# A change to a kernel

A Trainium2 kernel in raw Bass. Each change is traced through the code before it is run; then its result is given, and at the end why.

## The inputs

From the reference program:

~~~python
D_MODEL = 1024
BATCH = 1
SEQ = 256
DEPTH = 1
SSD_EXPAND = 2
SSD_D_INNER = SSD_EXPAND * D_MODEL
SSD_HEAD_DIM = 64
SSD_HEADS = SSD_D_INNER // SSD_HEAD_DIM
SSD_GROUPS = 4
SSD_HEADS_PER_GROUP = SSD_HEADS // SSD_GROUPS
SSD_STATE = 128
SSD_CONV = 4
SSD_CHUNK = 128
SSD_CONV_CH = SSD_D_INNER + 2 * SSD_GROUPS * SSD_STATE
SSD_DT_MIN = 0.001
SSD_DT_MAX = 0.1
DA_HEAD_DIM = 64
DA_HEADS = D_MODEL // (2 * DA_HEAD_DIM)
DA_V_DIM = 2 * DA_HEAD_DIM
DA_WIDTH = DA_HEADS * 2 * DA_HEAD_DIM
Q_BLOCK = 128
N_BRANCH = 2
D_FF = 2816
EPS = 1e-6
IN_SIZES = [SSD_D_INNER, SSD_CONV_CH, SSD_HEADS, DA_WIDTH, DA_WIDTH, DA_WIDTH, N_BRANCH * D_MODEL]
D_IN_PROJ = sum(IN_SIZES)
IN_SPLITS = np.cumsum(IN_SIZES)[:-1].tolist()
ROPE_THETA = 10000.0
BLOCK = 128
HEAD_DIM = 64
SWA_HEADS = 8
SWA_KV_HEADS = 2
SWA_GROUP = SWA_HEADS // SWA_KV_HEADS
WINDOW = 128
MLA_HEADS = 8
MLA_NOPE_DIM = 64
MLA_ROPE_DIM = 32
MLA_V_DIM = 64
MLA_QK_DIM = MLA_NOPE_DIM + MLA_ROPE_DIM
def setup_inputs(seed=0):
    out = dict(first_inputs(seed))
    for name, value in second_inputs(seed + 1).items():
        if name != "x":
            out[name + "_2"] = value
    return out
def setup_inputs(seed=0):
    import zlib
    import numpy as np
    out = dict(_drawn_inputs(seed))
    spreads = {}
    factors = {'gate_b': 8.0,
     'ssd_conv_b': 3.617,
     'ffn2_post_g': 3.24,
     'mix_norm_g_2': 8.0,
     'swa_sinks_2': 61.656,
     'q_norm_g_2': 8.0,
     'kv_norm_g_2': 8.0,
     'ffn_norm_g_2': 5.275,
     'final_norm_g_2': 8.237}
    for name, (base, spread) in spreads.items():
        noise = np.random.default_rng([zlib.crc32(name.encode()), seed]).standard_normal(out[name].shape)
        drawn = base * np.exp(spread * noise) if base else spread * noise
        out[name] = __import__('jax').numpy.asarray(drawn.astype(out[name].dtype))
    for name, factor in factors.items():
        out[name] = (out[name] * factor).astype(out[name].dtype)
    return out
~~~

## The kernel

This version passes the check below. Parts that the changes do not touch are left out, as marked.

~~~python
import math
from contextlib import ExitStack
import numpy as np
import concourse.bass as bass
from concourse import mybir
ALU = mybir.AluOpType
ACT = mybir.ActivationFunctionType
AX = mybir.AxisListType
F32 = mybir.dt.float32
F32R = mybir.dt.float32r
BF16 = mybir.dt.bfloat16
P = 128
D = 1024
KD = D // P
NT = 2
# ... lines 16 to 31 left out
RING = 5
UNIT = 2048
# ... lines 34 to 39 left out
U_FFN1 = 0
# ... lines 41 to 61 left out
U_END = U_FFN3 + len(FF)
# ... lines 63 to 75 left out
            [((SWA_HEADS + SWA_KV) * HD, SWA_KV * HD), (W_LAT + Q_RANK, KV_RANK + ROPE)]]
IN2_W = [sum(n for _, n in cols) for cols in IN2_COLS]
WIDTH = {U_XZ + 2: KD * SSD_HEADS}
WIDTH.update({U_IN2 + q: 4 * IN2_W[q // 2] for q in range(6)})
WIDTH.update({U_UQ + n: 3 * 384 for n in range(2)})
LOADS = [1] * U_END
# ... lines 82 to 87 stand in the diff
CHUNK = {}
for _u in (U_FFN1,):
    CHUNK[_u + FF_AT["a", 0]] = len(CHUNK)
CHUNK.update({U_XZ + m: len(CHUNK) + i for i, m in enumerate(
    m for m, (k, _, h) in enumerate(XZ) if k == "z" and h == 0)})
CHUNK.update({U_QKV + 8 + 2 * i: len(CHUNK) + i for i in range(2)})
# ... lines 94 to 97 left out
CHUNK.update({u: len(CHUNK) + i for i, u in enumerate(U_G2)})
CHUNK[U_FFN3 + FF_AT["a", 0]] = len(CHUNK)
PAIRS = [U_FFN1 + FF_AT["d", FF_STEPS - 2], U_DAW, U_DAW + 2, U_WOUT, U_WOUT + 2, U_FFN2 + FF_AT["d", FF_STEPS - 2],
         U_OSWA, U_OUT2, U_OUT2 + 2, U_FFN3 + FF_AT["d", FF_STEPS - 2]]
HALF = {u: n + 1 for n, u in enumerate(PAIRS)}
GC = {}
# ... lines 104 to 107 left out
N_COLS = _n
ROW = dict(dt_bias=0, a_log=32, skip=64, sinks=96)
N_ROWS = ROW["sinks"] + SWA_HEADS
def tables():
# ... lines 112 to 115 left out
    cols = dict(
# ... lines 117 to 133 left out
class Steps:
    def __init__(self, eng, sem):
        self.eng, self.sem, self.n = eng, sem, 0
    def inc(self, ins):
        self.n += 1
        ins.then_inc(self.sem, 1)
        return self.n
    def wait(self):
        self.eng.wait_ge(self.sem, self.n)
# ... lines 143 to 145 left out
def program(nc, w, out):
    with ExitStack() as ctx:
        def sb(name, shape, dt=F32):
            return ctx.enter_context(nc.sbuf_tensor(name, shape, dt))
        def sem(name):
            return ctx.enter_context(nc.semaphore(name))
        WL = sb("WL", [P, RING, UNIT], F32R)
        RAW = nc.alloc_sbuf_tensor_at("RAW", [P, RING, UNIT], F32, offset=nc.sbuf_base - 4 * RING * UNIT)
        WH = sb("WH", [P, RING, UNIT], F32R)
        H = sb("H", [P, NT, D])
        XN = sb("XN", [P, NT, D])
        XT = sb("XT", [P, KD, 2, TOK], F32R)
        XTH, XTL = XT[:, :, 0, :], XT[:, :, 1, :]
# ... lines 159 to 167 left out
        COLS = sb("COLS", [P, N_COLS])
# ... lines 169 to 173 left out
        SS = sb("SS", [P, 16])
        RS = sb("RS", [P, 16])
# ... lines 176 to 179 left out
        PS = [ACC[:, i, :] for i in range(4)]
        TOP = ctx.enter_context(nc.psum_tensor("TOP", [P, 4, 512], F32))
# ... lines 182 to 185 left out
        IDENT, UPTO, AFTER = tab("ident"), tab("upto"), tab("after")
# ... lines 187 to 214 left out
        def head_sm(q):
            n = 10 * (q % 3)
            return [SM[:, n + 2 * k:n + 2 * k + 2] for k in range(5)]
        GPRE = SCR[:, 2048:3072]
        BC = XN[:].rearrange("p t c -> p (t c)")
        SQT = GAIN[:, 0:1024].rearrange("p (j t) -> p j t", j=4)
# ... lines 221 to 227 stand in the diff
        gain_loaded, gpre_loaded, tile_half = map(sem, ("gain_loaded", "pre_gain_loaded", "first_tile_of_pair"))
        chunk_half = sem("chunk_half")
        act_steps, dve_steps, pool_steps = sem("act_steps"), sem("dve_steps"), sem("pool_steps")
        rstd_ok, xn_ok, xn_turned, xt_hi, xt_lo = map(sem, ("rstd_ok", "xn_ok", "xn_turned", "xt_hi", "xt_lo"))
        ident_loaded = sem("ident_loaded")
        kv_half = sem("kv_first_tile")
        gate0_kept = sem("gate0_kept")
        branch_half = sem("branch_half")
        h_turned = sem("hidden_turned")
        gate_ok, h_ready, hT_hi, hT_lo = map(sem, ("gate_ok", "hidden_ready", "hidden_hi", "hidden_lo"))
        rs_turned, rsb_ok = sem("row_factors_turned"), sem("row_factors_spread")
        low_kept, gate_sum, gate_scaled, gate_silu, up_sum, hidden_ok = map(
            sem, ("low_parts_kept", "gate_sums", "gate_scaled", "gate_silu", "up_sums", "hidden_products"))
        y_sq, y_rs, h_done = map(sem, ("y_squares", "y_rstd", "h_done"))
        out_ok, out_act, out_gained = sem("out_ok"), sem("out_scaled_by_act"), sem("out_gained")
        end_half, last_half = sem("last_unit_first_columns"), sem("last_rows_halves")
        conv_1, conv_done, conv_silu, x_turned, x_kept = map(
            sem, ("conv_first_tap", "conv_done", "conv_silu", "x_turned", "x_kept"))
        dt_raw, z_kept, qkv_kept = map(sem, ("dt_raw", "z_kept", "qkv_kept"))
        cum_kept, cum_stored, cum_spread = sem("cum_rows_kept"), sem("cum_rows_stored"), [
            sem(f"cum_rows_spread{n}") for n in range(2)]
        dt_abs, dt_exp, a_ok, cums, cums_exp, cum_cols = map(
            sem, ("dt_abs", "dt_exp", "a_ok", "cums", "cums_exp", "cum_columns"))
        ssd_cb, ssd_cbm, ssd_e, ssd_m, xdec_ok, ssd_y, ssd_st = map(
            sem, ("ssd_cb", "ssd_cb_masked", "ssd_decay", "ssd_mix", "ssd_xdec", "ssd_y", "ssd_state"))
        state_ok, skip_ok, y_read, y_gated, y_rms, ys_ok = map(
            sem, ("state_ok", "skip_ok", "y_read", "y_gated", "y_rms", "ys_ok"))
        k_turned, k_hi, k_lo = map(sem, ("k_turned", "k_hi", "k_lo"))
        lam_dot, lam_exp, lam_ok = map(sem, ("lam_dot", "lam_exp", "lam_ok"))
        scores, s_ready, p_exp, attn_ok, p_turned, p_kept, pv, o_kept, o_sq, o_rs, o_ok = map(
            sem, ("scores", "scores_masked", "probs", "attn_ok", "probs_turned", "probs_kept", "pv", "o_kept",
                  "o_squares", "o_rstd", "o_ok"))
        g_logit, gates_ok, merged, acc_read = map(sem, ("gate_logits", "gates_ok", "merged", "acc_read"))
        proj_kept, lat_rs, lat_ok, lat_turned, lat_hi, lat_lo, q_kept, kv_kept = map(
            sem, ("proj_kept", "lat_rstd", "lat_ok", "lat_turned", "lat_hi", "lat_lo", "q_kept", "kv_kept"))
        swa_roped, kdup_ok, swa_turned, swa_kept, mla_roped, kcat_ok, g2_kept, mla_turned, mla_kept = map(
            sem, ("swa_roped", "kdup_ok", "swa_turned", "swa_kept", "mla_roped", "kcat_ok", "gate2_kept",
                  "mla_turned", "mla_kept"))
        sc2, s2_ready, p2_exp, p2_turned, p2_kept, pv2, o2_kept, den_ok = map(
            sem, ("scores2", "scores2_masked", "probs2", "probs2_turned", "probs2_kept", "pv2", "o2_kept",
                  "denominators2"))
        post_no = {0: 0, 1: 1, 2: 2}
        def half_of(n):
            return slice((n % 2) * 512, (n % 2 + 1) * 512)
        def beside(r):
            return 2 if r in (2, 4, 6, 8) else 1
        def g2_bank(n, t):
            return (2, 0, 2, 0)[n] + t
        def gate_unit(n):
            return U_GATE + 2 * n - 2 if n else U_GATE0
        def gate_bank(n, t):
            return ((4, 0), (4, 5), (6, 7), (4, 5))[n][t]
        def in2_bank(n, t):
            return ((4, 5), (0, 1), (4, 5))[n][t]
        def q_bank(n):
            return 5 - n % 2 if n else 0
        def v_bank(n, t):
# ... lines 285 to 289 left out
        def _(sp):
            def load(c, src, wide, at=0, total=None):
                s = slot(c)
                rows = src.shape[0] // P
                total = total or wide
                if c >= RING:
                    sp.wait_ge(w_used, c - RING + 1)
                sp.dma_start(RAW[:, s, 0:rows * total].rearrange("p (k c) -> p k c", c=total)[:, :, at:at + wide],
                             src.rearrange("(k p) c -> p k c", p=P)).then_inc(raw[s], 16)
            def half_load(c, h, src, ranges):
                at, total = 0, sum(n for _, n in ranges)
                for c0, n in ranges:
                    load(c, src[512 * h:512 * (h + 1), c0:c0 + n], n, at, total)
                    at += n
            def gate_up(c, h, j, gate, up):
                for n, src in enumerate((gate, up)):
# ... lines 306 to 319 stand in the diff
                        sp.dma_start(ROWS[:], w["rows"].partition_broadcast(P)).then_inc(loaded, 16)
            def cols_units(u0, src, c0, n, wide=256):
                for j in range(n):
                    load(u0 + j, src[:, c0 + wide * j:c0 + wide * (j + 1)], wide)
            def chunk_units(u0, src, c0, n):
                for j in range(n):
                    half_load(u0 + j, j % 2, src, [(c0 + 512 * (j // 2), 512)])
            def rows_units(u0, src, n):
# ... lines 328 to 336 stand in the diff
                    half_load(U_XZ + m, h, w["w_in"], [(512 * n, 512)])
                else:
                    c0, wide = (C_DT, SSD_HEADS) if kind == "dt" else (C_XBC + 256 * n, 256)
                    load(U_XZ + m, w["w_in"][:, c0:c0 + wide], wide)
            cols_units(U_QKV, w["w_in"], C_Q, 8)
            chunk_units(U_QKV + 8, w["w_in"], C_Q + 2 * D, 4)
# ... lines 343 to 359 left out
            sp.wait_ge(out_ok, 1)
            sp.dma_start(x_out[:, 0, :], XN[:, 0, :]).then_inc(stored, 16)
            sp.wait_ge(out_ok, 2)
            sp.dma_start(x_out[:, 1, 512:1024], XN[:, 1, 512:1024]).then_inc(stored, 16)
            sp.wait_ge(out_act, 1)
            sp.dma_start(x_out[:, 1, 0:512], XN[:, 1, 0:512]).then_inc(stored, 16)
            sp.wait_ge(stored, 48)
        @block.scalar
        def _(act):
            own = Steps(act, act_steps)
            splits = iter(range(U_END))
            def split_hi():
                c = next(splits, None)
                if c is None:
                    return
                s, n = slot(c), WIDTH.get(c, UNIT)
                act.wait_ge(raw[s], 16 * LANDED[c])
                nc.scalar.activation(WH[:, s, 0:n], RAW[:, s, 0:n], ACT.Copy).then_inc(w_hi, 1)
            def rsqrt(dst, src, n, signal, eps_scale=1.0 / D):
                own.wait()
                own.link(nc.scalar.activation(dst, src, ACT.Ln, scale=eps_scale, bias=EPS))
                nc.scalar.activation(dst, dst, ACT.Exp, scale=-0.5).then_inc(signal, 1)
                act.wait_ge(signal, n)
            def ln_exp():
                nc.scalar.preload_act_table_set("natural_log_exp_and_others")
            def h_rstd(n, t):
# ... lines 386 to 392 stand in the diff
                own.link(nc.scalar.activation(RS[:, t:t + 1], SS[:, t:t + 1], ACT.Ln, scale=1.0 / D, bias=EPS))
                nc.scalar.activation(RS[:, t:t + 1], RS[:, t:t + 1], ACT.Exp, scale=-0.5).then_inc(rstd_ok, 1)
            def xn_hi(n, t):
                for q in range(2):
                    act.wait_ge(xn_turned, 4 * n + 2 * t + q + 1)
                    nc.scalar.activation(XTH[:, 4 * q:4 * q + 4, t * P:(t + 1) * P],
                                         PS[6 + q][:].rearrange("p (k c) -> p k c", k=4), ACT.Copy).then_inc(xt_hi, 1)
            def chunk_tile(a, b, t):
                act.wait_ge(w_used, b + 1) if t else act.wait_ge(chunk_half, CHUNK[a] + 1)
            def ffn(f, u0):
                n0 = FF_STEPS * f
                def low_parts(j, n):
                    act.wait_ge(w_used, u0 + FF_AT["gu"[n], j] + 1)
# ... lines 406 to 408 left out
                    nc.scalar.activation(LOW[n], TOP[:, bank:bank + 2, TOK:2 * TOK], ACT.Copy).then_inc(low_kept, 1)
# ... lines 410 to 412 left out
                def hidden_hi(j):
                    act.wait_ge(hidden_ok, (FF_STEPS - 1) * f + j)
                    if j == FF_STEPS - 1:
                        nc.scalar.activation(LASTH, US.rearrange("p (k c) -> p k c", k=4), ACT.Copy).then_inc(hT_hi, 1)
                    else:
                        nc.scalar.activation(KTH[:, half_of(j)], US, ACT.Copy).then_inc(hT_hi, 1)
                c = u0 + FF_AT["a", 0]
                for t in range(NT):
                    chunk_tile(c, c + 1, t)
                    act.wait_ge(rstd_ok, 4 * f + t + 1)
                    nc.scalar.activation(SG[:, t, :], PS[4 + t][:, 0:256], ACT.Silu,
                                         scale=RS[:, t:t + 1]).then_inc(gate_ok, 1)
# ... lines 425 to 431 stand in the diff
                    split_hi()
                    gate(j)
                    low_parts(j, 1)
                    if j < FF_STEPS - 2:
                        split_hi()
                    if j == FF_STEPS - 1:
                        split_hi()
                    hidden_hi(j)
                split_hi()
            def y_rstd(m, unit, t, half):
                act.wait_ge(w_used, unit + 1) if t else act.wait_ge(tile_half, HALF[unit - 1])
                own.wait()
                nc.scalar.activation(XN[:, t, :], ACC[:, 2 * t:2 * t + 2, :].rearrange("p b c -> p (b c)"),
# ... lines 445 to 481 left out
            def kt_hi(n, prev_unit, scale=1.0):
                act.wait_ge(k_turned, n + 1)
                act.wait_ge(w_used, prev_unit)
                nc.scalar.activation(KTH[:, half_of(n)], PS[7][:], ACT.Copy, scale=scale).then_inc(k_hi, 1)
            def products(n0, u0, n, scale=1.0, turned=False):
                for j in range(n):
                    if j or not turned:
                        if j == 2:
                            act.wait_ge(tile_half, HALF[u0])
                        kt_hi(n0 + j, u0 + j - 1, scale)
                    if n0 + j in (12, 20):
                        ln_exp()
                    if n0 == 8:
                        if j:
                            split_hi()
                    elif j == 1:
                        split_hi()
                        split_hi()
# ... lines 500 to 528 stand in the diff
                for t in range(NT):
                    chunk_tile(a, b, t)
                    nc.scalar.activation(BUF2[:, t, n * 512:(n + 1) * 512], PS[4 + t][:], ACT.Silu).then_inc(z_kept, 1)
            for m, (kind, n, h) in enumerate(XZ):
                c = U_XZ + m
                if kind == "x":
# ... lines 535 to 537 left out
                    for f in range(2):
                        j = 2 * n + f
                        tap = GC["conv_w"] + 3 * XBC_TILES + j
                        ins = nc.scalar.activation(CONV[:, f * TOK:(f + 1) * TOK],
                                                   PS[n % 2][:, f * TOK:(f + 1) * TOK], ACT.Identity,
                                                   scale=COLS[:, tap:tap + 1],
# ... lines 544 to 553 left out
                elif kind == "z":
# ... lines 555 to 560 left out
                    if (n, h) == (1, 1):
                        act.wait_ge(cums, 1)
                        nc.scalar.activation(CUMT[:], PS[3][0:2 * SSD_HEADS, P:2 * P], ACT.Copy).then_inc(cum_kept, 1)
# ... lines 564 to 576 left out
            def qkv(u):
                n = u - U_QKV
                split_hi()
                if n == 13:
                    for t in range(NT):
                        chunk_tile(U_GATE0, U_GATE0 + 1, t)
                        nc.scalar.activation(BUF1[:, t, 0:512], PS[gate_bank(0, t)][:], ACT.Copy).then_inc(gate0_kept, 1)
                elif n == 12:
                    pass
                elif n < 8:
                    act.wait_ge(w_used, u + 1)
                    nc.scalar.activation(QK[:, 2 * (n % 4):2 * (n % 4) + 2, n // 4, :],
                                         PS[q_bank(n)][:].rearrange("p (f t) -> p f t", f=2),
                                         ACT.Copy).then_inc(qkv_kept, 1)
                elif n % 2:
                    for t in range(NT):
                        chunk_tile(u - 1, u, t)
                        nc.scalar.activation(V[:, t, (n - 9) * 256:(n - 7) * 256], PS[v_bank(n // 2 - 4, t)][:],
                                             ACT.Copy).then_inc(qkv_kept, 1)
            qkv(U_QKV)
            u = U_QKV + 1
            for r in range(9):
                if r < 8:
# ... lines 600 to 606 left out
                    nc.scalar.activation(E, E, ACT.Exp, scale=-1.0).then_inc(ssd_e, 1)
                if r:
                    n = r - 1
                    if n % 2 == 0:
                        act.wait_ge(ssd_st, n + 1)
                        nc.scalar.activation(STATE, PS[6][:], ACT.Copy).then_inc(state_ok, 1)
# ... lines 613 to 621 left out
            for h in range(9):
                if h:
                    act.wait_ge(p_turned, h)
                    nc.scalar.activation(PT, PS[6][:, 0:384], ACT.Copy).then_inc(p_kept, 1)
# ... lines 626 to 665 left out
            def latent_squares(c0, rank, ss):
                for t in range(NT):
                    own.inc(nc.scalar.activation(V[:, t, 0:rank], PROJ[:, t, c0:c0 + rank], ACT.Square,
                                                 scale=rank ** -0.5, accum_out=SS[:, ss + t:ss + t + 1]))
            def latent_hi(name, banks, last):
                for j, (bank, k) in enumerate(banks):
                    ins = nc.scalar.activation(KTH[:, j * TOK:(j + 1) * TOK], PS[bank][:, k * TOK:(k + 1) * TOK], ACT.Copy,
                                               scale=COLS[:, GC[name] + j:GC[name] + j + 1])
                    if j in last:
                        ins.then_inc(lat_hi, 1)
            def uq_keep(n):
                act.wait_ge(w_used, U_UQ + n + 1)
                for t in range(NT):
                    nc.scalar.activation(QM[:, t, 4 * n:4 * n + 4, :].rearrange("p h c -> p (h c)"),
                                         PS[2 - 2 * n + t][:, 0:384], ACT.Copy).then_inc(q_kept, 1)
            def swa_keep(r):
                act.wait_ge(swa_turned, r + 1)
                dst = GAIN[:, r * 512:(r + 1) * 512]
                nc.scalar.activation(dst, PS[(6, 7, 6)[r]][:], ACT.Copy).then_inc(swa_kept, 1)
            def g2_keep(n):
                for t in range(NT):
                    chunk_tile(U_G2[n], U_G2[n] + 1, t)
                    nc.scalar.activation(BUF2[:, t, n * 512:(n + 1) * 512], PS[g2_bank(n, t)][:], ACT.Tanh,
                                         scale=0.5).then_inc(g2_kept, 1)
            def kv_keep(t):
                act.wait_ge(w_used, U_UKV + 1) if t else act.wait_ge(kv_half, 1)
                for h in range(2):
                    nc.scalar.activation(V[:, t, h * 512:(h + 1) * 512], PS[2 * t + h][:], ACT.Copy).then_inc(kv_kept, 1)
            for q in range(6):
                if q % 2:
                    for t in range(NT):
                        chunk_tile(U_IN2 + q - 1, U_IN2 + q, t)
                        nc.scalar.activation(PROJ[:, t, q // 2 * 512:q // 2 * 512 + IN2_W[q // 2]],
                                             PS[in2_bank(q // 2, t)][:, 0:IN2_W[q // 2]], ACT.Copy).then_inc(proj_kept, 1)
# ... lines 700 to 736 left out
            for q in range(18):
                if 7 <= q <= 14:
                    r = q - 7
                    act.wait_ge(mla_turned, r + 1)
                    nc.scalar.activation(QK[0:MLA_QK, r, :, :], PS[7][0:MLA_QK, :].rearrange("p (a t) -> p a t", a=2),
                                         ACT.Copy).then_inc(mla_kept, 1)
# ... lines 743 to 766 left out
                if 1 <= q <= 16:
# ... lines 768 to 770 left out
                    nc.scalar.activation(PT2[(q - 1) % 2], PS[5][:, 0:384], ACT.Copy).then_inc(p2_kept, 1)
# ... lines 772 to 785 left out
            nc.scalar.activation(RS[:, 1:2], RS[:, 1:2], ACT.Exp, scale=-0.5).then_inc(rstd_ok, 1)
            act.wait_ge(rstd_ok, NT * 6)
            act.wait_ge(out_gained, 1)
            nc.scalar.activation(XN[:, 1, 0:512], XN[:, 1, 0:512], ACT.Copy, scale=RS[:, 1:2]).then_inc(out_act, 1)
        @block.gpsimd
        def _(pool):
# ... lines 792 to 834 left out
            pool.wait_ge(xn_ok, 8)
# ... lines 836 to 847 left out
        def _(dve):
            own = Steps(dve, dve_steps)
            tt, ts, stt = nc.vector.tensor_tensor, nc.vector.tensor_scalar, nc.vector.scalar_tensor_tensor
            splits = iter(range(U_END))
            def split_lo():
                c = next(splits, None)
                if c is None:
                    return
                s, n = slot(c), WIDTH.get(c, UNIT)
                dve.wait_ge(w_hi, c + 1)
                tt(WL[:, s, 0:n], RAW[:, s, 0:n], WH[:, s, 0:n].bitcast(F32), ALU.subtract).then_inc(w_lo, 1)
            def xn(n, t):
# ... lines 860 to 864 left out
                for q in range(2):
# ... lines 866 to 870 left out
                    ins.then_inc(xn_ok, 1)
            def xn_lo(n, t):
                for q in range(2):
                    dve.wait_ge(xt_hi, 4 * n + 2 * t + q + 1)
                    a = (slice(None), slice(4 * q, 4 * q + 4), slice(t * P, (t + 1) * P))
                    tt(XTL[a], PS[6 + q][:].rearrange("p (k c) -> p k c", k=4), XTH[a].bitcast(F32),
                       ALU.subtract).then_inc(xt_lo, 1)
            def ffn(f, u0):
# ... lines 879 to 888 left out
                def hidden_lo(j):
                    dve.wait_ge(hT_hi, n0 + j + 1)
                    if j == FF_STEPS - 1:
                        tt(LASTL, US.rearrange("p (k c) -> p k c", k=4), LASTH.bitcast(F32),
                           ALU.subtract).then_inc(hT_lo, 1)
                    else:
                        tt(KTL[:, half_of(j)], US, KTH[:, half_of(j)].bitcast(F32), ALU.subtract).then_inc(hT_lo, 1)
                for t in range(NT):
                    dve.wait_ge(gate_ok, 2 * f + t + 1)
                    stt(HS[:, t, :], PS[4 + t][:, 256:512], RS[:, t:t + 1], SG[:, t, :], ALU.mult,
                        ALU.mult).then_inc(h_ready, 1)
                split_lo()
                dve.wait_ge(hT_hi, n0 + 1)
# ... lines 902 to 908 stand in the diff
                    dve.wait_ge(hidden_ok, (FF_STEPS - 1) * f + j - 1) if j > 1 else dve.wait_ge(h_ready, NT * (f + 1))
                    sums(j, 0, GS)
                    by_row(GS).then_inc(gate_scaled, 1)
                    split_lo()
                    dve.wait_ge(gate_silu, (FF_STEPS - 1) * f + j)
# ... lines 914 to 918 left out
                    if j < FF_STEPS - 2:
                        split_lo()
                    if j == FF_STEPS - 1:
                        split_lo()
# ... lines 923 to 935 left out
            def residual_normed(m, t):
# ... lines 937 to 939 left out
                for q in range(2):
# ... lines 941 to 947 left out
                    tt(XN[:, t, a], H[:, t, a], GPRE[:, a], ALU.mult).then_inc(xn_ok, 1)
# ... lines 949 to 987 left out
            def kt_lo(n, scale=None):
# ... lines 989 to 991 left out
                else:
                    ins = stt(KTL[:, half_of(n)], PS[7][:], scale, KTH[:, half_of(n)].bitcast(F32), ALU.mult, ALU.subtract)
                ins.then_inc(k_lo, 1)
            def chunk_tile(a, b, t):
                dve.wait_ge(w_used, b + 1) if t else dve.wait_ge(chunk_half, CHUNK[a] + 1)
            def products(n0, u0, n, scale=None, turned=False):
                for j in range(n):
                    if j or not turned:
                        kt_lo(n0 + j, scale)
                    if n0 == 8:
                        if 0 < j < n - 1:
                            split_lo()
                    elif j != 2:
                        split_lo()
# ... lines 1006 to 1031 stand in the diff
            dve.wait_ge(tab_loaded, 16)
            own.link(ts(SUBLN, SUBLN, 1.0 - LAM_INIT, None, ALU.mult))
            boundary(0, U_FFN1 + len(FF) - 1, 1)
            def x_keep(m):
                dve.wait_ge(x_turned, m + 1)
                nc.vector.tensor_copy(
                    BUF1[:, :, m * 256:(m + 1) * 256].rearrange("p t (f c) -> p f t c", f=2),
                    PS[6 + m % 2][:].rearrange("p (f t c) -> p f t c", f=2, t=NT)).then_inc(x_kept, 1)
            def step_sizes(c):
# ... lines 1041 to 1045 left out
                stt(DT[:, 1, :], DT[:, 0, :], -1.0, DT[:, 0, :], ALU.mult, ALU.min).then_inc(dt_abs, 1)
# ... lines 1047 to 1104 left out
            for r in range(9):
# ... lines 1106 to 1135 left out
                if r:
                    dve.wait_ge(y_rms, r)
                    stt(zs, Y, RS[:, 4:5], GAIN[:, g0(n) * GW:(g0(n) + 1) * GW], ALU.mult, ALU.mult).then_inc(ys_ok, 1)
# ... lines 1139 to 1191 left out
            def first_merge(gates, b, signal):
                t, cols = b // 2, slice((b % 2) * 512, (b % 2 + 1) * 512)
                tt(V[:, t, cols], PS[b][:], gates[:, t, cols], ALU.mult).then_inc(signal, 1)
# ... lines 1195 to 1221 left out
            for n in range(4):
# ... lines 1223 to 1226 left out
                cols = slice(n * 512, (n + 1) * 512)
# ... lines 1228 to 1299 left out
            def branch_merge(t):
                dve.wait_ge(g2_kept, 4)
                dve.wait_ge(w_used, U_OSWA + 2) if t else dve.wait_ge(tile_half, HALF[U_OSWA])
                for h in range(2):
                    a = BUF2[:, t, h * 512:(h + 1) * 512]
                    stt(a, a, 1.0, PS[2 * t + h][:], ALU.add, ALU.mult).then_inc(acc_read, 1)
# ... lines 1306 to 1368 left out
            stt(XN[:, 0, :], H[:, 0, :], RS[:, 0:1], GAIN[:, 0:D], ALU.mult, ALU.mult).then_inc(out_ok, 1)
            for h in range(2):
                dve.wait_ge(w_used, U_END) if h else dve.wait_ge(end_half, 1)
                a = slice(h * 512, (h + 1) * 512)
                tt(H[:, 1, a], PS[2 + h][:], H[:, 1, a], ALU.add).then_inc(last_half, 1)
                dve.wait_ge(last_half, h + 1)
                tt(XN[:, 1, a], H[:, 1, a], GAIN[:, a], ALU.mult).then_inc(out_gained, 1)
            dve.wait_ge(rstd_ok, NT * 6)
            dve.wait_ge(out_gained, 2)
            ts(XN[:, 1, 512:1024], XN[:, 1, 512:1024], RS[:, 1:2], None, ALU.mult).then_inc(out_ok, 1)
        @block.tensor
        def _(pe):
            mm = nc.tensor.matmul
            def turn_normed(n, t, q):
# ... lines 1383 to 1389 stand in the diff
                for k in range(4):
                    j = 4 * q + k
                    ins = nc.tensor.transpose(PS[6 + q][:, k * P:(k + 1) * P], src[:, t, j * P:(j + 1) * P], IDENT)
                ins.then_inc(xn_turned, 1)
            def first_tile(n):
                turn_normed(n, 0, 0)
                turn_normed(n, 0, 1)
            def norm(n, c, beside=None):
                pe.wait_ge(w_lo, c + 1)
                pe.wait_ge(xt_hi, 4 * n + 1)
                ps = PS[4][:, 0:chunk_width(c)]
                for k in range(4):
                    mm(ps, x_hi(k, 0), w_part(WH, c, k), start=k == 0, stop=False)
                    mm(ps, x_hi(k, 0), w_part(WL, c, k), start=False, stop=False)
                pe.wait_ge(xt_lo, 4 * n + 1)
                for k in range(4):
                    mm(ps, x_lo(k, 0), w_part(WH, c, k), start=False, stop=False)
                pe.wait_ge(w_lo, c + 2)
                pe.wait_ge(xt_lo, 4 * n + 2)
                if beside:
                    half(c + 1, 1, 0, 4).then_inc(chunk_half, 1)
                    pe.wait_ge(w_lo, c + 3)
# ... lines 1412 to 1414 left out
                else:
# ... lines 1416 to 1418 left out
                    half(c + 1, 1, 0, 4, range(ks, 4)).then_inc(chunk_half, 1)
                turn_normed(n, 1, 1)
                pe.wait_ge(xt_lo, 4 * n + 3)
                half(c, 0, 1, 5).then_inc(w_used, 1)
                pe.wait_ge(xt_lo, 4 * n + 4)
# ... lines 1424 to 1429 left out
            def x_hi(k, t):
                return XTH[:, k, t * P:(t + 1) * P]
            def x_lo(k, t):
                return XTL[:, k, t * P:(t + 1) * P]
            def half(c, h, t, bank, ks=range(4)):
                for k in ks:
                    ins = parts(PS[bank][:, 0:chunk_width(c)], x_hi(4 * h + k, t), x_lo(4 * h + k, t),
                                w_part(WH, c, k), w_part(WL, c, k), h == 0 and k == 0, h == 1 and k == 3)
                return ins
            def first_half(c, banks, free=None):
                pe.wait_ge(w_lo, c + 1)
# ... lines 1441 to 1445 left out
            def second_half(c, banks):
                pe.wait_ge(w_lo, c + 1)
                half(c, 1, 0, banks[0]).then_inc(chunk_half, 1)
# ... lines 1449 to 1453 left out
            def channels(c, bank):
                s = slot(c)
                pe.wait_ge(w_lo, c + 1)
# ... lines 1457 to 1479 left out
            def rows(c, first, last, banks=0, half=0, by_tile=None, tile_free=None):
                pe.wait_ge(w_lo, c + 1)
# ... lines 1482 to 1491 left out
            def ffn(f, u0, then=None):
                n0 = FF_STEPS * f
                def block(c, b, bank):
                    pe.wait_ge(w_lo, c + 1)
# ... lines 1496 to 1501 left out
                def turn_hidden():
                    pe.wait_ge(h_ready, 2 * f + 2)
                    for k in range(2):
                        for t in range(NT):
                            ins = nc.tensor.transpose(PS[3][:, k * TOK + t * P:k * TOK + (t + 1) * P],
                                                      HS[:, t, k * P:(k + 1) * P], IDENT)
                    ins.then_inc(h_turned, 1)
                    pe.wait_ge(rstd_ok, 4 * f + 2)
                    for t in range(NT):
                        ins = nc.tensor.transpose(PS[2][:, t * P:(t + 1) * P], RS[:, t:t + 1].to_broadcast([P, P]), IDENT)
                    ins.then_inc(rs_turned, 1)
                def down(j):
                    pe.wait_ge(hT_lo, n0 + j + 1)
                    if j == 0:
                        pe.wait_ge(rsb_ok, f + 1)
                    rows(u0 + FF_AT["d", j], j == 0, False, half=j % 2)
                for j in range(1, FF_STEPS):
                    c = u0 + FF_AT["g", j]
# ... lines 1520 to 1528 stand in the diff
                    block(c + 1, 1, 5).then_inc(w_used, 1)
                    if j < FF_STEPS - 2:
                        down(j - 1)
                s = FF_STEPS - 3
                for t in range(NT):
                    for n in range(3):
                        c = u0 + FF_AT["d", s + n]
                        pe.wait_ge(w_lo, c + 1)
                        pe.wait_ge(hT_lo, n0 + s + n + 1)
                        half_at = 2 if n == 2 else (s + n) % 2
                        if t and n == 2 and f == 2:
                            for h in range(2):
                                for k in range(2):
                                    ws = slice(k * D + h * 512, k * D + (h + 1) * 512)
# ... lines 1543 to 1561 left out
            def pair_rows(u, i, t, half, first, last, then=None):
                c = u + i
                pe.wait_ge(w_lo, c + 1)
# ... lines 1565 to 1577 left out
            def by_pairs(n0, u0, src, ready=None, turned=False, then=None, next_norm=None):
# ... lines 1579 to 1584 left out
                for s in range(4):
                    pe.wait_ge(k_lo, n0 + s + 1)
                    pair_rows(u0 + s // 2 * 2, 0, s % 2, (n0 + s) % 2, s < 2, False)
# ... lines 1588 to 1591 left out
                    pair_rows(u0 + s // 2 * 2, 1, s % 2, (n0 + s) % 2, False, s >= 2, next_norm if s == 3 else None)
            def turn_rows(n, src, k0):
                if n:
                    pe.wait_ge(k_lo, n)
                for k in range(2):
                    for t in range(NT):
                        ins = nc.tensor.transpose(PS[7][:, k * TOK + t * P:k * TOK + (t + 1) * P],
                                                  src[:, t, (k0 + k) * P:(k0 + k + 1) * P], IDENT)
# ... lines 1600 to 1618 stand in the diff
            def turn_x(n):
                pe.wait_ge(conv_silu, n + 1)
                if n >= 2:
                    pe.wait_ge(x_kept, n - 1)
                for f in range(2):
                    for t in range(NT):
                        ins = nc.tensor.transpose(PS[6 + n % 2][:, f * TOK + t * P:f * TOK + (t + 1) * P],
                                                  XSIL[:, f * TOK + t * P:f * TOK + (t + 1) * P], IDENT)
                ins.then_inc(x_turned, 1)
            for m, (kind, n, h) in enumerate(XZ):
                c = U_XZ + m
                if kind == "x":
# ... lines 1631 to 1637 left out
                elif kind == "dt":
                    narrow(c, 1, SSD_HEADS, 1, range(KD)).then_inc(w_used, 1)
# ... lines 1640 to 1711 left out
            for h in range(9):
                if h == 8:
                    pe.wait_ge(s_ready, 8)
                    pe.wait_ge(w_lo, gate_unit(1) + 1)
# ... lines 1716 to 1767 left out
            by_pairs(8, U_DAW, XN, ready=lambda s: pe.wait_ge(o_ok, s + 1), turned=True, then=first_merged)
# ... lines 1769 to 1779 left out
            def up_queries(n):
                c = U_UQ + n
                pe.wait_ge(w_lo, c + 1)
# ... lines 1783 to 1801 left out
            def g2_piece(n, h, t):
                c = U_G2[n] + h
                pe.wait_ge(w_lo, c + 1)
# ... lines 1805 to 1807 left out
                elif h:
                    ins.then_inc(chunk_half, 1)
            def kv_piece(t):
                c = U_UKV
                pe.wait_ge(w_lo, c + 1)
# ... lines 1813 to 1819 left out
            def mla_piece(n, t, first_out=False):
                c = U_OMLA + n
                pe.wait_ge(w_lo, c + 1)
# ... lines 1823 to 1888 left out
            def cover(q):
# ... lines 1890 to 1937 left out
                else:
                    pe.wait_ge(k_lo, 19)
                    pe.wait_ge(acc_read, 8)
                    pe.wait_ge(w_lo, U_OMLA + 1)
# ... lines 1942 to 1981 left out
def kernel(**inputs):
# ... lines 1983 to 1987 left out
    cols = [tiles(v[k][0]) for k in ("ffn1_pre_g", "q_norm_g_2", "kv_norm_g_2", "da_subln_g", "ssd_conv_b")]
# ... lines 1989 to 2005 left out
~~~

## The check

Each version is built for the chip and then run in the instruction-level simulator with its race detector on. The run must end, and the outputs must be finite and agree with the reference within bounds. A version can fail by a data race, a semaphore race, a deadlock, NaN or inf, wrong values, a read of memory that it has not written, or a refusal by the build. The simulator fills memory that was never written with NaN and refuses most reads of bytes that still belong to an earlier tile. The race detector takes semaphore waits and drains, with what follows from them, as order. Queue order serves between TensorE's matmuls and transposes, except in the row-tile case below; on another engine it does not order a compute instruction's write after an earlier compute instruction's read, whatever the distance. It also counts as data races, when nothing orders them, two engines on one PSUM bank and 32-partition quadrant, reads included; two matmuls from different row tiles of one tiling mode into one bank and quadrant; and two Pool instructions in which different Q7 cores both read or both write the same 16 partitions, the cores being counted from each operand's start partition. A wait on an engine's compute instruction covers its earlier compute instructions. Most reads of SBUF or PSUM bytes last written under another tensor's name are refused, padding included.

## Change 1, to the kernel above

~~~diff
--- before.py
+++ after.py
@@ -82,6 +82,7 @@
 for _u in (U_FFN1, U_FFN2, U_FFN3):
     for (_k, _j), _n in FF_AT.items():
         LOADS[_u + _n] = 2 if _k in "ab" else 1
+LOADS[0] = LOADS[1] = 0
 for _q in range(6):
     LOADS[U_IN2 + _q] = len(IN2_COLS[_q // 2])
 LANDED = [sum(LOADS[_u % RING:_u + 1:RING]) for _u in range(U_END)]
@@ -221,7 +222,11 @@
         SKT = GAIN[:, 1024:1536].rearrange("p (j t) -> p j t", j=2)
         raw = [sem(f"weights_loaded{i}") for i in range(RING)]
         w_hi, w_lo, w_used = sem("weights_hi"), sem("weights_lo"), sem("weights_used")
-        x_loaded = [sem(f"x_loaded{t}") for t in range(NT)]
+        x_loaded = [[sem("x_loaded0_first"), sem("x_loaded0_second")], [sem("x_loaded1")]]
+        first_loaded = [sem(f"first_unit_loaded{k}") for k in range(4)]
+        second_loaded = [sem(f"second_unit_loaded{h}") for h in range(2)]
+        second_hi, second_lo, x_first = sem("second_unit_hi"), sem("second_unit_lo"), sem("first_rows_hi")
+        x_first_lo = sem("first_rows_lo")
         loaded, tab_loaded, stored = sem("loaded"), sem("tables_loaded"), sem("stored")
         lam_loaded = sem("lam_loaded")
         first_hi, first_lo = sem("first_unit_hi"), sem("first_unit_lo")
@@ -306,14 +311,14 @@
                     load(c, src[512 * h:512 * (h + 1), j * 256:(j + 1) * 256], 256, n * 256, 512)
             def ffn_loads(u0, gate, up, down):
                 for n, (kind, j) in enumerate(FF):
-                    if kind == "d":
+                    if u0 == U_FFN1 and n < 2:
+                        pass
+                    elif kind == "d":
                         load(u0 + n, down[j * 256:(j + 1) * 256, :], D)
                     elif kind in "gu":
                         load(u0 + n, (gate if kind == "g" else up)[:, j * 256:(j + 1) * 256], 256)
                     else:
                         gate_up(u0 + n, "ab".index(kind), j, gate, up)
-                    if u0 == U_FFN1 and n == 0:
-                        sp.dma_start(H[:, 1, :], x_in[:, 1, :]).then_inc(x_loaded[1], 16)
                     if u0 == U_FFN1 and n == 6:
                         sp.dma_start(TAB[:, P:], w["tables"][:, P:]).then_inc(tab_loaded, 16)
                         sp.dma_start(COLS[:, KD:], w["cols"][:, KD:]).then_inc(loaded, 16)
@@ -328,9 +333,17 @@
                 for j in range(n):
                     load(u0 + j, src[256 * j:256 * (j + 1), :], D)
             x_in, x_out = (a.rearrange("o (t p) d -> p (o t) d", p=P) for a in (w["x"], out))
-            sp.dma_start(H[:, 0, :], x_in[:, 0, :]).then_inc(x_loaded[0], 16)
-            sp.dma_start(IDENT, w["tables"][:, 0:P]).then_inc(ident_loaded, 16)
-            sp.dma_start(COLS[:, 0:KD], w["cols"][:, 0:KD]).then_inc(ident_loaded, 16)
+            sp.dma_start(H[:, 0, 0:512], x_in[:, 0, 0:512]).then_inc(x_loaded[0][0], 16)
+            for k in range(4):
+                sp.dma_start(RAW[:, 0, k * 512:k * 512 + 256],
+                             w["ffn1_w_gate"][k * P:(k + 1) * P, 0:256]).then_inc(first_loaded[k], 16)
+            sp.dma_start(H[:, 1, :], x_in[:, 1, :]).then_inc(x_loaded[1][0], 16)
+            for h in range(2):
+                part = RAW[:, 1, h * 1024:(h + 1) * 1024].rearrange("p (k c) -> p k c", c=512)
+                for n, src in enumerate((w["ffn1_w_gate"], w["ffn1_w_up"])):
+                    sp.dma_start(part[:, :, n * 256:(n + 1) * 256],
+                                 src[512 + 256 * h:768 + 256 * h, 0:256].rearrange("(k p) c -> p k c", p=P)
+                                 ).then_inc(second_loaded[h], 16)
             ffn_loads(U_FFN1, w["ffn1_w_gate"], w["ffn1_w_up"], w["ffn1_w_down"])
             for m, (kind, n, h) in enumerate(XZ):
                 if kind == "z":
@@ -386,7 +399,8 @@
                 if n:
                     act.wait_ge(h_done, NT * (n - 1) + t + 1)
                 else:
-                    act.wait_ge(x_loaded[t], 16)
+                    for part in x_loaded[t]:
+                        act.wait_ge(part, 16)
                 own.wait() if own.n else None
                 junk = JUNK if n in (0, 2, 4) else XN[:, t, :]
                 own.link(nc.scalar.activation(junk, H[:, t, :], ACT.Square, accum_out=SS[:, t:t + 1]))
@@ -425,7 +439,8 @@
                 split_hi()
                 act.wait_ge(h_turned, f + 1)
                 nc.scalar.activation(KTH[:, half_of(0)], PS[3], ACT.Copy).then_inc(hT_hi, 1)
-                split_hi()
+                if f:
+                    split_hi()
                 for j in range(1, FF_STEPS):
                     split_hi()
                     low_parts(j, 0)
@@ -500,29 +515,46 @@
                     elif j == 2:
                         split_hi()
             def x_hi(t, q):
-                act.wait_ge(ident_loaded, 32)
                 act.wait_ge(xn_turned, 2 * t + q + 1)
                 for k in range(4 * q, 4 * q + 4):
                     ins = nc.scalar.activation(XTH[:, k, t * P:(t + 1) * P], PS[6 + q][:, k % 4 * P:(k % 4 + 1) * P],
                                                ACT.Copy, scale=COLS[:, k:k + 1])
                 ins.then_inc(xt_hi, 1)
-            def first_unit_hi():
-                act.wait_ge(raw[0], 16 * LANDED[next(splits)])
+            def first_hi_parts():
+                next(splits)
+                act.wait_ge(ident_loaded, 32)
+                act.wait_ge(xn_turned, 1)
                 for k in range(4):
+                    ins = nc.scalar.activation(XTH[:, k, 0:P], PS[6][:, k * P:(k + 1) * P], ACT.Copy, scale=COLS[:, k:k + 1])
+                    ins.then_inc(x_first, 1) if k < 3 else ins.then_inc(xt_hi, 1)
+                    act.wait_ge(first_loaded[k], 32)
                     a = slice(k * 512, (k + 1) * 512)
                     ins = nc.scalar.activation(WH[:, 0, a], RAW[:, 0, a], ACT.Copy)
                     ins.then_inc(first_hi, 1) if k < 3 else ins.then_inc(w_hi, 1)
+            def second_unit_hi():
+                next(splits)
+                for h in range(2):
+                    act.wait_ge(second_loaded[h], 32)
+                    a = slice(h * 1024, (h + 1) * 1024)
+                    nc.scalar.activation(WH[:, 1, a], RAW[:, 1, a], ACT.Copy).then_inc(w_hi if h else second_hi, 1)
+            act.dma_start(IDENT, w["tables"][:, 0:P]).then_inc(ident_loaded, 16)
+            act.dma_start(COLS[:, 0:KD], w["cols"][:, 0:KD]).then_inc(ident_loaded, 16)
+            for k in range(4):
+                act.dma_start(RAW[:, 0, k * 512 + 256:(k + 1) * 512],
+                              w["ffn1_w_up"][k * P:(k + 1) * P, 0:256]).then_inc(first_loaded[k], 16)
+            act.dma_start(H[:, 0, 512:1024],
+                          w["x"].rearrange("o (t p) d -> p (o t) d", p=P)[:, 0, 512:1024]).then_inc(x_loaded[0][1], 16)
             ln_exp()
-            x_hi(0, 0)
+            first_hi_parts()
             x_hi(0, 1)
-            first_unit_hi()
+            x_hi(1, 0)
+            second_unit_hi()
+            x_hi(1, 1)
+            split_hi()
             h_rstd(0, 0)
-            x_hi(1, 0)
+            h_rstd(0, 1)
             split_hi()
-            x_hi(1, 1)
-            h_rstd(0, 1)
             nc.scalar.preload_act_table(ACT.Silu)
-            split_hi()
             ffn(0, U_FFN1)
             boundary(0, U_FFN1 + len(FF) - 1, True)
             def z_silu(n, a, b):
@@ -902,7 +934,8 @@
                 tt(KTL[:, half_of(0)], PS[3], KTH[:, half_of(0)].bitcast(F32), ALU.subtract).then_inc(hT_lo, 1)
                 dve.wait_ge(rs_turned, f + 1)
                 nc.vector.tensor_copy(RSB, PS[2][:, 0:TOK]).then_inc(rsb_ok, 1)
-                split_lo()
+                if f:
+                    split_lo()
                 dve.wait_ge(rsb_ok, f + 1)
                 for j in range(1, FF_STEPS):
                     split_lo()
@@ -1006,26 +1039,36 @@
                         if j == 1:
                             split_lo()
             def x_lo(t, q):
-                dve.wait_ge(ident_loaded, 32)
                 dve.wait_ge(xt_hi, 2 * t + q + 1)
                 for k in range(4 * q, 4 * q + 4):
                     a = XTH[:, k, t * P:(t + 1) * P]
                     ins = stt(XTL[:, k, t * P:(t + 1) * P], PS[6 + q][:, k % 4 * P:(k % 4 + 1) * P], COLS[:, k:k + 1],
                               a.bitcast(F32), ALU.mult, ALU.subtract)
                 ins.then_inc(xt_lo, 1)
-            def first_unit_lo():
+            def first_lo_parts():
                 next(splits)
+                dve.wait_ge(ident_loaded, 32)
                 for k in range(4):
+                    dve.wait_ge(x_first, k + 1) if k < 3 else dve.wait_ge(xt_hi, 1)
+                    ins = stt(XTL[:, k, 0:P], PS[6][:, k * P:(k + 1) * P], COLS[:, k:k + 1], XTH[:, k, 0:P].bitcast(F32),
+                              ALU.mult, ALU.subtract)
+                    ins.then_inc(x_first_lo, 1) if k < 3 else ins.then_inc(xt_lo, 1)
                     a = slice(k * 512, (k + 1) * 512)
                     dve.wait_ge(first_hi, k + 1) if k < 3 else dve.wait_ge(w_hi, 1)
                     ins = tt(WL[:, 0, a], RAW[:, 0, a], WH[:, 0, a].bitcast(F32), ALU.subtract)
                     ins.then_inc(first_lo, 1) if k < 3 else ins.then_inc(w_lo, 1)
-            x_lo(0, 0)
+            def second_unit_lo():
+                next(splits)
+                for h in range(2):
+                    dve.wait_ge(w_hi, 2) if h else dve.wait_ge(second_hi, 1)
+                    a = slice(h * 1024, (h + 1) * 1024)
+                    tt(WL[:, 1, a], RAW[:, 1, a], WH[:, 1, a].bitcast(F32), ALU.subtract).then_inc(w_lo if h else second_lo, 1)
+            first_lo_parts()
             x_lo(0, 1)
-            first_unit_lo()
             x_lo(1, 0)
+            second_unit_lo()
+            x_lo(1, 1)
             split_lo()
-            x_lo(1, 1)
             split_lo()
             ffn(0, U_FFN1)
             dve.wait_ge(loaded, 32)
@@ -1383,7 +1426,7 @@
                 if n:
                     pe.wait_ge(xn_ok, 4 * (n - 1) + 2 * t + q + 1)
                 else:
-                    pe.wait_ge(x_loaded[t], 16)
+                    pe.wait_ge(x_loaded[t][-1 if t else q], 16)
                 if t:
                     pe.wait_ge(xt_lo, 4 * n + q + 1)
                 src = XN if n else H
@@ -1520,9 +1563,11 @@
                     if j > 1:
                         pe.wait_ge(gate_sum, (FF_STEPS - 1) * f + j - 1)
                     block(c, 0, 6)
-                    if j == 1:
+                    if j == 1 and f:
                         turn_hidden()
                     block(c, 1, 7).then_inc(w_used, 1)
+                    if j == 1 and not f:
+                        turn_hidden()
                     if j > 1:
                         pe.wait_ge(up_sum, (FF_STEPS - 1) * f + j - 1)
                     block(c + 1, 0, 4)
@@ -1600,19 +1645,28 @@
                 ins.then_inc(k_turned, 1)
             def first_norm(c):
                 for k in range(4):
-                    pe.wait_ge(first_lo, k + 1) if k < 3 else pe.wait_ge(w_lo, c + 1)
-                    pe.wait_ge(xt_lo, 1)
+                    if k < 3:
+                        pe.wait_ge(first_lo, k + 1)
+                        pe.wait_ge(x_first_lo, k + 1)
+                    else:
+                        pe.wait_ge(w_lo, c + 1)
+                        pe.wait_ge(xt_lo, 1)
                     half(c, 0, 0, 4, (k,))
-                    if k % 2:
-                        turn_normed(0, 1, k // 2)
+                    if k == 1:
+                        turn_normed(0, 0, 1)
+                turn_normed(0, 1, 0)
                 pe.wait_ge(xt_lo, 3)
                 half(c, 0, 1, 5).then_inc(w_used, 1)
+                pe.wait_ge(second_lo, 1)
+                pe.wait_ge(xt_lo, 2)
+                half(c + 1, 1, 0, 4, (0, 1))
+                turn_normed(0, 1, 1)
                 pe.wait_ge(w_lo, c + 2)
-                half(c + 1, 1, 0, 4).then_inc(chunk_half, 1)
+                half(c + 1, 1, 0, 4, (2, 3)).then_inc(chunk_half, 1)
                 pe.wait_ge(xt_lo, 4)
                 half(c + 1, 1, 1, 5).then_inc(w_used, 1)
             pe.wait_ge(ident_loaded, 32)
-            first_tile(0)
+            turn_normed(0, 0, 0)
             first_norm(U_FFN1)
             ffn(0, U_FFN1, then=lambda: first_tile(1))
             norm(1, U_XZ, lambda h: narrow(U_XZ + 2, 1, SSD_HEADS, 0, range(4 * h, 4 * h + 4)))
~~~

### Trace

1. The hunks, in order.
- `LOADS[0] = LOADS[1] = 0`: lowers `LANDED` for slots 0 and 1.
- Semaphores: `x_loaded` is nested, and ten are new in net.
- `ffn_loads`: units 0 and 1 are skipped, and the `H[:, 1, :]` load moves out.
- SP start: half of `H[:, 0]`, four gate pieces into `RAW[:, 0]`, `H[:, 1]`, four pieces into `RAW[:, 1]`.
- `h_rstd`: waits on every part of `x_loaded[t]`.
- ACT `ffn`: one `split_hi` is skipped for `f == 0`.
- ACT start: `first_hi_parts`, `second_unit_hi`, seven DMAs. Touches PS[6], PS[7], XTH, WH.
- DVE `ffn`: one `split_lo` is skipped for `f == 0`.
- DVE start: `first_lo_parts`, `second_unit_lo`. Touches PS[6], XTL, WL.
- `turn_normed`: new index into `x_loaded`.
- PE `ffn`: `turn_hidden` moves after `block(c, 1, 7)` for `f == 0`.
- `first_norm`: reordered, banks 4 to 7.

2. `LANDED` against `raw`. With `RING = 5`, slot 0 holds units 0, 5, 10 and slot 1 holds 1, 6, 11. Units 0 and 1 no longer increment `raw`. `LANDED[5]` equals `LOADS[5]` and `LANDED[6]` equals `LOADS[6]`, which matches the increments. Unit 5 waits for `w_used >= 1` and unit 6 for `w_used >= 2`. PE gives 1 at `half(c, 0, 1, 5)`, after `w_lo >= 1`, and 2 at `half(c + 1, 1, 1, 5)`, after `w_lo >= 2`. The reuse of both slots stays ordered.

3. Load contents and semaphores.
- `first_loaded[k]` gets 16 from SP (gate rows `k*128..`, columns `k*512..k*512+256`) and 16 from ACT (up, columns `k*512+256..(k+1)*512`). The wait is for 32, the full sum. For k = 3 the columns are 1536..2048. The layout equals that of `gate_up` with total 512.
- `second_loaded[h]` gets two DMAs and is waited at 32. Rows are 512..768 for h = 0 and 768..1024 for h = 1.
- `x_loaded[t][-1 if t else q]`: tile 0 waits for half q, which holds the columns `j*P` for j = 4q..4q+3. Tile 1 waits for its single semaphore.
- `ident_loaded` still sums to 32.
No wait here can be met by a partial set, and all DMAs are plain copies on HWDGE queues.

4. Split counts. The old ACT order consumed three units before `ffn` (first unit and two `split_hi`). The new order consumes four: `first_hi_parts`, `second_unit_hi` and two `split_hi`. One is dropped inside `ffn` for `f == 0`, so the totals agree. DVE goes likewise from three to four, with one dropped. Units 2 and 3 have `c < RING`, so their loads wait for nothing. `w_hi` counts 1 at k = 3 of the first unit and 2 at h = 1 of the second, which is what `dve.wait_ge(w_hi, 1)` and `dve.wait_ge(w_hi, 2)` expect.

5. Removed waits. `x_hi` and `x_lo` lose `wait_ge(ident_loaded, 32)`. Both engines now execute that wait at the head of `first_hi_parts` and `first_lo_parts`, before any read of `COLS`. That suspicion closes on those two lines.

6. PS[6] in the first parts. PE's `turn_normed(0, 0, 0)` writes `PS[6][:, k*P:(k+1)*P]` for k = 0..3 on all 128 partitions and increments `xn_turned` to 1. PS[6] is one 512-column fp32 bank. The ACT queue, by hand:
- a0: read `PS[6][:, 0:128]`, `x_first` = 1
- wait `first_loaded[0] >= 32`; w0: RAW to WH, `first_hi` = 1
- a1: read `PS[6][:, 128:256]`, `x_first` = 2
- wait `first_loaded[1]`; w1
- a2: read `PS[6][:, 256:384]`, `x_first` = 3; w2
- a3: read `PS[6][:, 384:512]`, `xt_hi` = 1; w3, `w_hi` = 1

The DVE queue:
- wait `x_first >= 1`; d0: `stt` reads `PS[6][:, 0:128]`, `x_first_lo` = 1
- wait `first_hi >= 1`; WL piece 0
- wait `x_first >= 2`; d1 reads `PS[6][:, 128:256]`
- d2 after `x_first >= 3`, d3 after `xt_hi >= 1`

7. Is d0 ordered against a1? d0 waits only for a0. The waits before a1 are `ident_loaded`, `xn_turned >= 1` and `first_loaded[0]`. Their increments come from DMAs and from a transpose that precedes d0. ACT has no wait on `x_first_lo`, `first_lo` or any other DVE signal within `first_hi_parts`. In the other direction, d0 precedes the wait `x_first >= 2` on DVE, so it does not follow a1. The pair is unordered. The same holds for d0 and d1 against a2, and for d0, d1 and d2 against a3. Only d3 follows every ACT read, through `xt_hi >= 1`.

8. Do disjoint columns or read-only access excuse the pair? The Trainium skill, "PSUM — Partial Sum Buffer", states that two engines on one bank and quadrant collide, ScalarE read against VectorE read included, and also at disjoint columns. The check counts the same case as a data race. Both instructions cover 128 partitions, so all four quadrants of bank 6 are shared. The old code avoided this because `x_lo(0, 0)` waited for `xt_hi >= 1`, given by the last of the four ACT reads. The per-k interleaving gives that up. This is a bank conflict that exists on every schedule.

9. PE against banks 6 and 7. `turn_normed(0, 0, 1)` writes PS[7] for the first time, and `x_hi(0, 1)` waits `xn_turned >= 2`. `turn_normed(0, 1, 0)` waits `xt_lo >= 1`, which is d3 and follows all reads of PS[6]. `turn_normed(0, 1, 1)` waits `xt_lo >= 2`, the last read of PS[7]. `x_lo(t, q)` waits for the whole `x_hi(t, q)`. These accesses are ordered.

10. Deadlock. `xn_turned` counts 1, 2, 3, 4 in the order (0,0), (0,1), (1,0), (1,1). The second transpose comes after k = 1, which needs only `first_lo >= 2` and `x_first_lo >= 2`. `pe.wait_ge(xt_lo, 3)` needs `x_hi(1, 0)`, which needs transpose 3, already issued. `second_lo >= 1` needs `second_unit_hi`, which stands before `x_hi(1, 1)` on ACT and does not need transpose 4. `w_lo >= 2` comes from `second_unit_lo`, before `x_lo(1, 1)`. The start-up has no cycle.

11. The moved `turn_hidden`. It now follows `block(c, 1, 7).then_inc(w_used, 1)`, writes PS[3] and PS[2], and waits for `h_ready` and `rstd_ok`. ACT produces `gate_ok` before any `low_parts`, so no cycle appears in the printed lines. The body of `block` and the bank choice of `low_parts` are left out. In PS[4], `start` falls on k = 0 of unit c and `stop` on k = 3 of unit c + 1, with PS[5] a separate bank, so the accumulation is intact.

12. Weighing. Loads, counts and PE ordering close in steps 2 to 5 and 9 to 11. The one fault found is the unordered pair of ACT and DVE reads of bank PS[6] from steps 6 to 8. It lies in the first instructions of the run and does not depend on timing, since no semaphore links d0 and a1. The forecast is a data race reported as a PSUM bank conflict on PS[6].

Verdict before the run: it fails with a data race (chance of passing: 4 in 100).

### Result

The version failed with a data race.

~~~text
PsumBankConflict: PSUM bank conflict (core 0): DVE READ(TOP) and the earlier Activation READ(TOP) both use PSUM bank 6, partitions 0-31, and nothing orders them: the earlier instruction is Activation instruction #14 and engine DVE is only synchronized with Activation instructions through #8.
Prior Instruction I-466 : ACT Activation out=[dt.float32r@XT_set+1536:[[4096, 128], [1, 128]]] in=[dt.float32@TOP_set+1408:[[2048, 128], [1, 128]], 0, dt.float32@COLS_set+3:[[134, 128], [1, 1]], 0] func=ActivationFunctionType.Copy  update:S[xt_hi]++1
Current Instruction I-2069 : DVE TensorScalarPtr wait:S[first_rows_hi]>=1 out=[dt.float32r@XT_set+256:[[4096, 128], [1, 128]]] in=[dt.float32@TOP_set+1024:[[2048, 128], [1, 128]], dt.float32@COLS_set:[[134, 128], [1, 1]], dt.float32@XT_set:[[4096, 128], [1, 128]]] op0=AluOpType.mult reverse0=False op1=AluOpType.subtract reverse1=False apply_transpose=False is_tensor_scalar_addr=False is_scalar_tensor_tensor=True is_tensor_tensor_scan=False negate_second_output=False  update:S[first_rows_lo]++1
~~~

## Trying a fix

Steps 6 to 8 found it: Activation #14 is a3 (`xt_hi`), the DVE read is d0, and #8 is a0 (`x_first`). A repair must order all four ACT reads of bank 6 before d0; grouping them before the weight pieces keeps the piecewise weight split.

~~~diff
--- before.py
+++ after.py
@@ -226,5 +226,5 @@
         first_loaded = [sem(f"first_unit_loaded{k}") for k in range(4)]
         second_loaded = [sem(f"second_unit_loaded{h}") for h in range(2)]
-        second_hi, second_lo, x_first = sem("second_unit_hi"), sem("second_unit_lo"), sem("first_rows_hi")
+        second_hi, second_lo = sem("second_unit_hi"), sem("second_unit_lo")
         x_first_lo = sem("first_rows_lo")
         loaded, tab_loaded, stored = sem("loaded"), sem("tables_loaded"), sem("stored")
@@ -527,5 +527,6 @@
                 for k in range(4):
                     ins = nc.scalar.activation(XTH[:, k, 0:P], PS[6][:, k * P:(k + 1) * P], ACT.Copy, scale=COLS[:, k:k + 1])
-                    ins.then_inc(x_first, 1) if k < 3 else ins.then_inc(xt_hi, 1)
+                ins.then_inc(xt_hi, 1)
+                for k in range(4):
                     act.wait_ge(first_loaded[k], 32)
                     a = slice(k * 512, (k + 1) * 512)
@@ -1049,6 +1050,6 @@
                 next(splits)
                 dve.wait_ge(ident_loaded, 32)
+                dve.wait_ge(xt_hi, 1)
                 for k in range(4):
-                    dve.wait_ge(x_first, k + 1) if k < 3 else dve.wait_ge(xt_hi, 1)
                     ins = stt(XTL[:, k, 0:P], PS[6][:, k * P:(k + 1) * P], COLS[:, k:k + 1], XTH[:, k, 0:P].bitcast(F32),
                               ALU.mult, ALU.subtract)
~~~

DVE now reaches bank 6 only after the `xt_hi` increment of the fourth ACT read, which covers the earlier three; ACT's next PSUM read is in bank 7. The four reads need only `ident_loaded` and `xn_turned`, so no cycle arises, and `xt_hi` still counts 1. The remaining risk is a fault hidden until now, perhaps around the moved `turn_hidden` or where `JUNK` lies, which rest on left-out lines. A pass is likely. Chance of passing: 85 in 100.

The patched version passed the check.

The run bears out the cause: with the four ACT reads grouped and DVE waiting for `xt_hi`, the conflict is gone, and no second fault shows; the patched version was not run on a chip. The patch cures the fault. It gives up `x_first`, the per-piece hand-over of the bank 6 pieces from ACT to DVE; `first_hi` still hands over the weight pieces one by one. `dve.wait_ge(xt_hi, 1)` before the DVE loop would also order the reads without regrouping ACT's, but no run tested it alone. The try's "must order all four ACT reads of bank 6 before d0" is too strict: ACT could instead wait for each DVE read before its own next read of the bank, or the pieces could lie in separate banks.

## Why change 1 failed

The rule is the check's, and the Trainium skill, "PSUM — Partial Sum Buffer", agrees: two engines on one bank and quadrant collide, reads and disjoint columns included. By that page an overlap on a chip gives status 1004 and mostly wrong read data (not run). In the original kernel one wait in `x_lo(0, 0)`, for the increment on the last of ACT's four reads, protected the four DVE reads after it; the change kept that wait for the fourth piece only.

The trace in hindsight. Steps 6 to 8 decided it; step 7 lists the very pair that the message names. One number is false. Step 1 says "ten are new in net"; the count is eleven: one more `x_loaded`, four `first_loaded`, two `second_loaded`, `second_hi`, `second_lo`, `x_first` and `x_first_lo`. Step 8's "on every schedule" holds for the missing order; a collision on a chip also needs the two reads to overlap in time. Step 6 took `PS[6]` as one bank although the lines that extend `PS` into `TOP` are left out; the message confirms it. Step 11 rested on the left-out body of `block` and bank choice of `low_parts`, as it says. The patched version keeps the moved `turn_hidden`, the loads and the split counts, so those doubts close for the check only.

To carry over. When a hand-over of a PSUM tile from ScalarE to VectorE is split into per-piece signals, check that each piece has its own bank or quadrant, or that waits order every two reads of one bank and quadrant by the two engines, in either direction. The simplest such order lets the second engine's first read wait for the first engine's last read of that bank. Disjoint columns and read-only access do not separate them.
